# A change to a kernel

A Trainium2 kernel in raw Bass. Each change is traced through the code before it is run; then its result is given, and at the end why.

## The inputs

From the reference program:

~~~python
D_MODEL = 1024
BATCH = 1
SEQ = 256
DEPTH = 1
CHUNK = 64
Q_BLOCK = 128
ATT_HEADS = 8
ATT_HEAD_DIM = 64
ATT_WIDTH = ATT_HEADS * ATT_HEAD_DIM
IDX_HEADS = 8
IDX_DIM = 64
TOPK_MAX = 256
REL_BUCKETS = 32
REL_MAX_DIST = 1024
CONV_CH = 512
CONV_WIDTH = 31
N_BRANCH = 2
PEER_HEADS = 8
N_KEYS = 128
N_EXPERTS = N_KEYS * N_KEYS
PEER_QDIM = 256
PEER_HALF = PEER_QDIM // 2
PEER_TOPK = 16
PEER_TOKEN_BLOCK = 128
PLE_DIM = 256
EPS = 1e-6
IN_WIDTHS = (ATT_WIDTH, ATT_WIDTH, ATT_WIDTH, IDX_HEADS * IDX_DIM, IDX_DIM, IDX_HEADS, 2 * CONV_CH, N_BRANCH * D_MODEL)
IN_TOTAL = 3 * ATT_WIDTH + IDX_HEADS * IDX_DIM + IDX_DIM + IDX_HEADS + 2 * CONV_CH + N_BRANCH * D_MODEL
CTX_LEN = 256
GRID_W = 64
D_MIX = D_MODEL
D_CONV = D_MIX // 2
D_RWKV = D_MIX - D_CONV
RWKV_HEAD = 64
RWKV_HEADS = D_RWKV // RWKV_HEAD
W_LORA = 64
A_LORA = 64
G_LORA = 128
N_DIR = 2
D_FF = ((8 * D_MODEL // 3 + 127) // 128) * 128
PROJ = 3 * D_CONV + 3 * D_RWKV + W_LORA + A_LORA + G_LORA
def setup_inputs(seed=0):
    out = dict(first_inputs(seed))
    for name, value in second_inputs(seed + 1).items():
        if name != "x":
            out[name + "_2"] = value
    return out
def setup_inputs(seed=0):
    import zlib
    import numpy as np
    out = dict(_drawn_inputs(seed))
    spreads = {}
    factors = {'rel_bias': 3.026,
     'b_gate': 5.868,
     'q_norm_g': 3.935,
     'k_norm_g': 4.287,
     'conv_ln_b': 3.869,
     'ple_norm_g': 6.212,
     'ctx_2': 8.0,
     'c_ctx_2': 8.0,
     'ada_b_2': 4.541,
     'rw_w0_2': 3.631,
     'rw_w_up_2': 8.0,
     'rw_a0_2': 2.868,
     'rw_k_k_2': 24.172,
     'rw_k_a_2': 8.0,
     'rw_ln_g_2': 5.931,
     'rw_ln_b_2': 64.0,
     'ffn_conv_b_2': 40.77,
     'norm2_g_2': 3.113}
    for name, (base, spread) in spreads.items():
        noise = np.random.default_rng([zlib.crc32(name.encode()), seed]).standard_normal(out[name].shape)
        drawn = base * np.exp(spread * noise) if base else spread * noise
        out[name] = __import__('jax').numpy.asarray(drawn.astype(out[name].dtype))
    for name, factor in factors.items():
        out[name] = (out[name] * factor).astype(out[name].dtype)
    return out
~~~

## The kernel

This version passes the check below. Parts that the changes do not touch are left out, as marked.

~~~python
from contextlib import ExitStack
import math
import numpy as np
import concourse.bass as bass
from concourse import mybir
F32 = mybir.dt.float32
U32 = mybir.dt.uint32
ALU = mybir.AluOpType
ACT = mybir.ActivationFunctionType
AX_X = mybir.AxisListType.X
P = 128
T = 256
TB = T // P
D = 1024
DC = D // P
# ... lines 16 to 19 left out
CC = CONV_CH // P
# ... lines 21 to 23 left out
PH, NK, PK = 8, 128, 16
NSEL = PH * PK
QUARTERS = 4
# ... lines 27 to 43 left out
QUADS, QP = 4, 32
ADA_SLOTS = 4
WSLOTS = 2
ARENA = 35488
# ... lines 48 to 108 left out
def weight_tiles(dram):
# ... lines 110 to 112 left out
    def part(w, k0, kc, c0, n, at=0):
# ... lines 114 to 150 left out
def build(nc, dram, out_dram):
# ... lines 152 to 154 left out
    tile_at = {name: i for i, (name, _, _) in enumerate(tiles)}
    with ExitStack() as ctx:
        sems = {}
        def S(name):
            if name not in sems:
                sems[name] = ctx.enter_context(nc.semaphore(name))
            return sems[name]
# ... lines 162 to 165 left out
        class Steps:
            def __init__(self, eng, name):
                self.eng, self.sem, self.n = eng, S(name), 0
            def run(self, ins):
                ins.then_inc(self.sem, 1)
                self.n += 1
            def settle(self, behind=0):
                if self.n > behind:
                    self.eng.wait_ge(self.sem, self.n - behind)
            def link(self, ins):
                self.run(ins)
                self.settle()
# ... lines 178 to 185 left out
        modT = sb("mod", [P, 6 * DC, 2])
        scaleT = sb("mod_scale", [P, 3, DC])
        onemka = sb("onemka", [P, RC])
        arena = sb("arena", [P, ARENA])
        def K(name, p=P):
            at, n = KC[name]
            return const[0:p, at:at + n]
        def C(name, i=0, n=1):
            at = SC[name][0] + i
            return small[:, at:at + n]
        PS = whole(ctx.enter_context(nc.psum_tensor("psum", [P, 8, 512], F32)), [P, 8, 512])
        G = [PS[:, 2 * i:2 * i + 2, :].rearrange("p i n -> p (i n)") for i in range(2)]
        AUX = PS[:, 4:8, :]
        class Region:
            def __init__(self, at=0):
                self.at = at
            def take(self, n, dt=F32):
                a = arena[:, self.at:self.at + n]
                self.at += n
                assert self.at <= ARENA, self.at
                return a if dt == F32 else a.bitcast(dt)
# ... lines 207 to 209 left out
        sg = chunks(CC)
# ... lines 211 to 238 left out
        onehot = biasm[0:REL_BUCKETS, 3 * P:6 * P]
        relb = biasm[0:REL_BUCKETS, 6 * P:6 * P + AH]
# ... lines 241 to 247 stand in the diff
        dots, gelu, acts = [r.take(RING).rearrange("p (g n) -> p g n", n=GROUP) for _ in range(3)]
        diag = r.take(RING * QP).rearrange("p (g n) -> p g n", g=RING)
        rows = r.take(RING * 2 * D).rearrange("p (g n) -> p g n", g=RING)
        high = r.take(2 * D).rearrange("p (g n) -> p g n", g=2)
        quad_ring = ring[:, tile_at["ple_proj0"] % WSLOTS, 1024:4096].rearrange("p (g n) -> p g n", g=QUADS - 1)
# ... lines 253 to 256 left out
        gatebc = Region(after_mod).take(2 * D).rearrange("p (g n) -> p g n", g=2)
# ... lines 258 to 286 left out
        def scan_memory(full, r, free, beside=None):
# ... lines 288 to 322 left out
        class Split(Region):
            def take(self, n, dt=F32):
                if self.at < after_rows < self.at + n:
                    self.at = hold
                return Region.take(self, n, dt)
        r = Split(0)
        gup = r.take(512)
        x_m = scan_memory(True, r, [r.take(1024), r.take(1024)])
        cb = r.take(1024).rearrange("p (c t) -> p c t", c=RC)
# ... lines 332 to 337 stand in the diff
        facc = r.take(4 * T).rearrange("p (i t) -> p i t", i=4)
        fsil = r.take(4 * T).rearrange("p (i t) -> p i t", i=4)
        fgbc = r.take(D)
        assert r.at <= after_rows
        quad_last = Region(ctx_end).take(D)
# ... lines 343 to 346 left out
        x_m.tiles = ("x_k", "x_lora", "x_v")
        x_m.wide = [AUX[:, 2 * i:2 * i + 2, :].rearrange("p i n -> p (i n)") for i in range(2)]
        x_m.roots = x_m.wide[0]
        x_back = Scan()
        x_back.full, x_back.tiles, x_back.wide = x_m.full, x_m.tiles, x_m.wide
# ... lines 352 to 356 left out
        slot = [ring[:, tile_at[name] % WSLOTS, :].rearrange("p (i n) -> p i n", i=4) for name in ("x_cx", "x_cb")]
# ... lines 358 to 364 left out
        x_m.apart, ctx_m.apart, x_back.apart = False, False, True
# ... lines 366 to 368 left out
        def bc(ap, *shape):
            while len(ap.shape) < len(shape):
                ap = ap.unsqueeze(len(ap.shape))
            return ap.to_broadcast(list(shape))
        n_parts = [0, 0]
        landed_at = []
        for i, (_, _, parts) in enumerate(tiles):
# ... lines 376 to 397 left out
        def pe_tile(pe, name, buffer=True):
            i = tile_at[name]
            _, width, parts = tiles[i]
# ... lines 401 to 449 left out
        def act_norm(act, tag, src, dst, col, ready=(), gain=False):
# ... lines 451 to 456 left out
            nc.scalar.activation(stat[:, col + 2:col + 4], stat[:, col:col + 2], ACT.Sqrt, scale=1.0 / D,
                                 bias=K("eps")).then_inc(S("norm_root"), 1)
# ... lines 459 to 462 left out
        def dve_norm(dve, steps, tag, src, dst, col, gain=None, ready=()):
# ... lines 464 to 470 left out
            for b in range(TB) if gain is not None else (1,):
# ... lines 472 to 474 left out
                else:
                    ins = nc.vector.scalar_tensor_tensor(dst[:, b, :], src[:, b, :], r_, gain, ALU.mult, ALU.mult)
# ... lines 477 to 493 left out
        def copy_turned(eng, tag, banks, gain, shift, dst, odd, which=None):
# ... lines 495 to 512 left out
        ROOT_COLS = dict(n1=0, n2=8, n3=16, n4=32, n5=40, n6=48)
# ... lines 514 to 538 left out
        def act_squares(act, tag, b, i=None, junk=None):
            src = halves_of(xres, b, i)
            at = 1024 if b else 512
            junk = normed_flat[:, at:at + src.shape[-1]] if junk is None else junk
            nc.scalar.activation(junk, src, ACT.Square, accum_out=square_sum(tag, b, i or 0)).then_inc(S("norm_act"), 1)
# ... lines 544 to 548 left out
        def act_root(act, tag, b, whole_sum=False):
# ... lines 550 to 562 left out
            nc.scalar.activation(root_of(tag, b), square_sum(tag, b, 0 if whole_sum else 1), ACT.Sqrt, scale=1.0 / D,
                                 bias=bias).then_inc(S("norm_act"), 1)
# ... lines 565 to 568 left out
        def dve_squares(dve, tag, junk, i=1):
# ... lines 570 to 579 left out
                nc.vector.tensor_scalar(norm_diag[:, b, :], K("ident"), root_of(tag, b), None, ALU.mult).then_inc(
                    S("norm_dve"), 1)
# ... lines 582 to 615 left out
        def copy_chunks(eng, tag, gain, shift, odd):
            for c in range(odd, DC, 2):
# ... lines 618 to 624 left out
                else:
                    ins = nc.scalar.activation(actT[:, c, :], ps, ACT.Identity, scale=gain(c),
                                               bias=shift(c) if shift else 0.0)
# ... lines 628 to 636 left out
            pe_norm_tile(pe, "n1", "glu_g")
# ... lines 638 to 723 left out
                pe_tokens(pe, f"mix_out{i}", mixT)
        def act_first(act):
# ... lines 726 to 732 stand in the diff
            act_root(act, "n1", 1, whole_sum=True)
            act.wait_ge(S("small_in"), 16)
            copy_chunks(act, "n1", lambda c: C("attn_g", c), None, 0)
            act.wait_ge(S("c_in"), 16)
            nc.scalar.activation(silu_c, silu_c, ACT.Silu).then_inc(S("silu_c"), 1)
            act.wait_ge(S("const_rest"), 16)
            nc.scalar.activation(sg, feat(product(act, "glu_g")), ACT.Sigmoid).then_inc(freed("glu_g"), 1)
            for g, name in enumerate(("q", "k")):
                nc.scalar.copy(qk[:, 2 * g:2 * g + 2, :], toks(product(act, name))).then_inc(freed(name), 1)
            act.wait_ge(freed("k"), tile_at["k"] // 2 + 1)
            act.wait_ge(freed("q"), tile_at["q"] // 2 + 1)
            nc.scalar.activation(qksq, qk, ACT.Square).then_inc(S("qk_sq"), 1)
            nc.scalar.copy(vtok, toks(product(act, "v"))).then_inc(freed("v"), 1)
            act.wait_ge(S("toep_pe"), 1)
            nc.scalar.copy(toep, AUX[:, :, :].rearrange("p i (h t) -> p (i h) t", h=2)).then_inc(S("toep_cp"), 1)
            act.wait_ge(S("qk_ss"), 1)
            nc.scalar.activation(qks, qks, ACT.Sqrt, scale=1.0 / HD, bias=K("eps")).then_inc(S("qk_rt"), 1)
            nc.scalar.copy(qiT, feat(product(act, "qi"))).then_inc(freed("qi"), 1)
            out = product(act, "kiwi")
            nc.scalar.copy(kiT, out[:, 0:T])
            nc.scalar.copy(wi, out[:, 512:512 + TB * AH].rearrange("p (b n) -> p b n", b=TB)).then_inc(freed("kiwi"), 1)
            act.wait_ge(freed("kiwi"), tile_at["kiwi"] // 2 + 1)
            act.wait_ge(freed("qi"), tile_at["qi"] // 2 + 1)
            act.sem_inc(S("qi_cp"), 2)
            act.wait_ge(S("qk_t"), 1)
            nc.scalar.activation(qT, AUX[:, 0:2, :].rearrange("p i (c t) -> p (i c) t", t=T), ACT.Copy,
                                 scale=C("q_g")).then_inc(S("qT_cp"), 1)
# ... lines 760 to 765 left out
            def gates_of(i):
                ps = feat(product(act, f"gate{i}"))
                for c in range(4):
                    ins = nc.scalar.activation(gates[:, 4 * i + c, :], ps[:, c, :], ACT.Sigmoid,
                                               bias=C("b_gate", 4 * i + c))
                ins.then_inc(freed(f"gate{i}"), 1)
            gates_of(0)
# ... lines 773 to 779 stand in the diff
                                     bias=C("conv_ln_b", c)).then_inc(S("cvT_ok"), 1)
            for b in range(TB):
# ... lines 782 to 787 left out
                nc.scalar.copy(prT[:, 0:m, :], AUX[:, 0:m // 4, :].rearrange("p i (h t) -> p (i h) t", t=P)).then_inc(
                    S("pt_cp"), 1)
                act.wait_ge(S("av_pe"), b + 1)
                nc.scalar.copy(attT[:, :, b * P:(b + 1) * P],
                               AUX[:, 0, :].rearrange("p (c t) -> p c t", c=4)).then_inc(S("av_cp"), 1)
        def dve_first(dve, st):
# ... lines 794 to 801 left out
            mod = dve_modulation(dve, st)
# ... lines 803 to 807 left out
            dve.wait_ge(freed("glu_g"), tile_at["glu_g"] // 2 + 1)
            nc.vector.tensor_tensor(upad[:, :, TAPS - 1:], ps, sg, ALU.mult).then_inc(freed("glu_a"), 1)
# ... lines 810 to 833 left out
            for b in range(TB):
# ... lines 835 to 839 left out
                for s_ in range(1, AH):
                    w = wi[:, b, HEAD[s_]:HEAD[s_] + 1]
                    ins = nc.vector.scalar_tensor_tensor(score[:, 0:n], logit[:, s_, 0:n], w, score[:, 0:n],
# ... lines 843 to 914 left out
        def wait_freed(eng, name):
            eng.wait_ge(freed(name), tile_at[name] // 2 + 1)
        CONST_HEAD = KC["flip"][0]
        def sp_start(sp):
            sp.dma_start(xres, dram["x"].rearrange("(b p) d -> p b d", p=P)).then_inc(S("x_in"), 16)
            sp.dma_start(const[:, 0:CONST_HEAD], dram["const"][:, 0:CONST_HEAD]).then_inc(S("const_in"), 16)
            sp.dma_start(small[:, :], dram["small"]).then_inc(S("small_in"), 16)
        def pool_first(pool):
            pool.dma_start(relb, dram["rel_bias"]).then_inc(S("rel_in"), 16)
            pool.dma_start(onehot, dram["onehot"]).then_inc(S("rel_in"), 16)
# ... lines 925 to 928 left out
            pool.dma_start(toepf.rearrange("p (s t) -> p s t", s=AH), overlap).then_inc(S("rel_in"), 16)
            pool.dma_start(keysT, dram["keysT"]).then_inc(S("keys_in"), 16)
# ... lines 931 to 960 stand in the diff
        GROUPS = PER_TURN * TURNS
        SUMS = AUX[:, 0:2, :]
        SUM_READS = 3
        assert TURNS * RING == NSEL and RING % QUADS == 0 and GROUP * 2 == QUADS
        def rows_ahead(b, t, g):
            return t * RING + (NSEL * b + g * GROUP)
        def turn_slots(b, t, first=0, count=RING):
# ... lines 968 to 970 left out
        SELECT_PIECES = 10
        SELECT_EVERY = 8
# ... lines 973 to 1061 left out
        def act_queries(act):
# ... lines 1063 to 1071 left out
            copy_chunks(act, "n2", lambda c: C("ffn_g", c), None, 0)
            act.wait_ge(S("norm_dve"), norm_at("dve", "n2", "row1"))
            act.dma_start(normed_rows.rearrange("(b p) d -> p b d", p=P), normed).then_inc(S("normed_out"), 16)
# ... lines 1075 to 1081 stand in the diff
                    act.wait_ge(S("chunk_pe"), chunks_before("n2") + DC)
                    for half in range(2):
                        act_quad_tokens(act, half)
            for _ in act_select(act, 0, 0):
# ... lines 1086 to 1088 left out
        def act_query(act, i):
            nc.scalar.copy(qpT[:, 4 * i:4 * i + 4, :], feat(product(act, f"peer_q{i}"))).then_inc(freed(f"peer_q{i}"), 1)
        def act_scores(act, i):
            for b in range(TB):
                act.wait_ge(S("sc_pe"), TB * i + b + 1)
                nc.scalar.copy(sc[b][:, 4 * i:4 * i + 4, :],
                               AUX[:, score_bank(i, b), :].rearrange("p (g n) -> p g n", n=P)).then_inc(S("sc_cp"), 1)
# ... lines 1096 to 1110 left out
        def dve_queries(dve, st, mod):
# ... lines 1112 to 1115 left out
            copy_chunks(dve, "n2", lambda c: C("ffn_g", c), None, 1)
            dve.wait_ge(S("gbc_in"), 16)
            dve.wait_ge(S("chunk_pe"), chunks_before("n2") + DC)
            for b in range(TB):
                nc.vector.scalar_tensor_tensor(normed[:, b, :], xres[:, b, :], root_of("n2", b), gbc,
# ... lines 1121 to 1137 stand in the diff
            heads = range(quarter * PH // QUARTERS, (quarter + 1) * PH // QUARTERS)
            n_h = len(heads)
# ... lines 1140 to 1272 left out
        def pe_group(pe, b, t, g, count):
            pe.wait_ge(S("diag_ok"), rows_ahead(b, t, g) + count)
            for i in range(2):
                for k, pos, n, filled in turn_slots(b, t, g * GROUP, count):
                    first = isinstance(t, int) and t == 0 and k < QUADS
# ... lines 1278 to 1282 left out
        def groups_of_rows(eng, group, b, first, last):
            while first < last:
# ... lines 1285 to 1288 left out
                else:
# ... lines 1290 to 1295 left out
                    first = PER_TURN * end
# ... lines 1297 to 1304 left out
        def dve_rows_out(dve, b):
            dve.wait_ge(S("row_used"), NSEL * (b + 1))
# ... lines 1307 to 1314 left out
        def act_ple(act):
# ... lines 1316 to 1318 left out
            act_squares(act, "n3", 1, 0)
            act_first_half(act, "n3")
# ... lines 1321 to 1326 stand in the diff
            nc.scalar.activation(halves_of(sgate, 0, 1), toks(half_product(act, "ple_gate1", 0))[:, 0, :],
                                 ACT.Sigmoid).then_inc(S("ple_sig"), 1)
            act.wait_ge(S("ple_ok"), 1)
            for b in range(TB):
                act_squares(act, "n4", b, 0)
# ... lines 1332 to 1337 left out
        def dve_ple(dve, st):
            dve.wait_ge(S("sums_read"), SUM_READS * TB)
# ... lines 1340 to 1345 stand in the diff
            nc.vector.tensor_tensor(xres[:, :, cols], xres[:, :, cols], sgate[:, :, cols],
                                    ALU.add).then_inc(S("ple_ok"), 1)
            for b in range(TB):
# ... lines 1349 to 1351 left out
                    dve.wait_ge(S("ple_sig"), 1)
                g, x = halves_of(sgate, b, 1), halves_of(xres, b, 1)
# ... lines 1354 to 1360 stand in the diff
            act.wait_ge(S("dots_ok"), GROUPS)
            act_load(act, "pT", pT, dram["pT"].rearrange("(k p) t -> p k t", p=P))
        def act_ple_proj(act):
            for i in range(2):
# ... lines 1365 to 1390 stand in the diff
            act_load(sp, "lora", loraup, dram["lora_up"].rearrange("d p n -> p d n"))
            sp.wait_ge(S("sc_pe"), QUARTERS * TB)
            act_load(sp, "ctx", ctok, dram["ctx"].rearrange("(b p) d -> p b d", p=P))
        def act_ctx_norm(act):
            act_norm(act, "nc", ctok, cnormed, 24, ready=[("act_load", act_loaded("ctx"))])
        def dve_ctx_norm(dve, st):
            dve_norm(dve, st, "nc", ctok, cnormed, 24, ready=[("act_load", act_loaded("ctx"))])
        def modulated(norm):
            g, first, n, _ = NORMS[norm]
# ... lines 1400 to 1473 left out
        def dve_scan_common(dve, st, m, t):
            wait_freed(dve, m.tiles[0])
            if not m.full:
                product(dve, "ctx_lora")
            for c in range(RC):
                st.run(nc.vector.tensor_scalar(m.kk[:, c, :], m.k[:, c, :], C("k_k", c), None, ALU.mult))
            st.settle()
            nc.vector.tensor_tensor(m.e, m.kk, m.kk, ALU.mult).then_inc(S(t + "sq_kk"), 1)
            yield
            dve.wait_ge(S(t + "kk_pe"), 1)
            nc.vector.tensor_scalar(per_head, m.roots[:, 0:16], float(HD), 1e-24, ALU.mult, ALU.max).then_inc(S(t + "kk_dve"), 1)
            yield
            yield
            dve.wait_ge(S(t + "kk_rt"), 1)
            nc.vector.reciprocal(per_head, per_head).then_inc(S(t + "kk_dve"), 1)
            yield
            dve.wait_ge(S(t + "kk_pe"), 2)
            nc.vector.tensor_tensor(m.kk, m.kk, feat(m.roots), ALU.mult).then_inc(S(t + "kk_dve"), 1)
            dve.wait_ge(S(t + "kk_dve"), 3)
            dve.wait_ge(S(t + "vt_cp"), 1)
            yield
# ... lines 1495 to 1530 left out
        def act_direction(act, m, t, d):
# ... lines 1532 to 1544 left out
            for c in range(RC):
                ins = nc.scalar.activation(m.kd[:, c, :], m.b[:, c, :], ACT.Identity, scale=C("k_a", c),
                                           bias=onemka[:, c:c + 1])
# ... lines 1548 to 1563 left out
        def dve_direction(dve, st, m, t, d):
# ... lines 1565 to 1579 left out
            ins = nc.vector.tensor_tensor(by_chunk(m.y), bc(m.pc, P, RC * NCH, CH), by_chunk(m.cum), ALU.subtract)
            if d:
                st.link(ins)
                yield STEP
                ins = nc.vector.tensor_tensor(m.cum, m.y, m.L, ALU.add)
# ... lines 1585 to 1627 left out
        def pe_pair(pe, m, t, d, j):
            full, pair = m.full, 2 * d + j
# ... lines 1630 to 1648 left out
            row = lambda a: lambda g, c, q: a[half[g], q, chunk[c]]
# ... lines 1650 to 1700 left out
        def act_pair(act, m, t, d, j):
            full, pair = m.full, 2 * d + j
            sv_ = Solve(act, full)
            bk = banks_of(full)
            if pair:
                sv_.wait("pe", pair - 1, sv_.events["pe"][-1])
# ... lines 1707 to 1709 left out
            nc.scalar.copy(m.sX[:, :, :, 0:HD], m.atok[:, j, :].rearrange("p (q g n) -> p g q n", q=RC, g=2)).then_inc(
                sv_.sem("act"), 1)
            yield
            sv_.wait("pe", pair, "BV")
            nc.scalar.copy(m.sX[:, :, :, HD:P], heads_of(bk[2], 256)).then_inc(sv_.sem("act"), 1)
            for n in range(SOLVE_LEVELS - 1):
                if n == 1:
                    sv_.wait("dve", pair, "V0")
                if n < SOLVE_LEVELS - 2:
                    sv_.wait("pe", pair, f"ST{n}")
                    nc.scalar.copy(m.sAT[:, (n + 1) % 2], heads_of(bk[0], 0)).then_inc(sv_.sem("act"), 1)
                sv_.wait("pe", pair, f"S{n}")
                nc.scalar.copy(m.sA[:, (n + 1) % 2], heads_of(bk[1], 0)).then_inc(sv_.sem("act"), 1)
                yield
            yield
            sv_.wait("pe", pair, "X")
# ... lines 1726 to 1731 stand in the diff
            full, pair = m.full, 2 * d + j
            sv_ = Solve(dve, full)
            bk = banks_of(full)
            tj = slice(j * P, (j + 1) * P)
            each = lambda name: K(name).unsqueeze(1).unsqueeze(1).to_broadcast([P, 2, RC, CH])
            over_t, over_s, with_diag, minus = [each(x) for x in masks_of(d)]
            for event, dst, bank, mask in (("A", m.sA[:, 0], 1, over_s), ("AT", m.sAT[:, 0], 0, over_t),
                                           ("B", m.sB, 2, over_t)):
                sv_.wait("pe", pair, event)
                nc.vector.tensor_tensor(dst, heads_of(bk[bank], 0), mask, ALU.mult).then_inc(sv_.sem("dve"), 1)
            sv_.wait("dve", pair, "AT")
            nc.vector.tensor_tensor(m.sV, each("ident2"), m.sAT[:, 0], ALU.subtract).then_inc(sv_.sem("dve"), 1)
            if full:
                sv_.wait("pe", pair, "H")
# ... lines 1746 to 1749 left out
            for n in range(1, SOLVE_LEVELS):
                sv_.wait("pe", pair, f"V{n}")
                sv_.wait("dve", pair, f"V{n - 1}")
                nc.vector.tensor_tensor(m.sV, m.sV, heads_of(bk[2], 0), ALU.add).then_inc(sv_.sem("dve"), 1)
                yield
            sv_.wait("pe", pair, "X")
            nc.vector.tensor_copy(m.sX[:, 0], four_of(bk[1][:, 0, :])).then_inc(sv_.sem("dve"), 1)
            yield
            sv_.wait("pe", pair, "M")
            dst = by_chunks(m.MT, d, j)
            nc.vector.tensor_tensor(dst, dst, heads_of(PS[:, 0:2, :], 0), ALU.add).then_inc(sv_.sem("dve"), 1)
            if full:
# ... lines 1762 to 1769 left out
                else:
                    ins = nc.vector.tensor_tensor(dst, dst, src, ALU.add)
# ... lines 1772 to 1781 left out
        def pe_chain(pe, m, t):
            sv_ = Solve(pe, m.full)
            sv_.wait("dve", 3, sv_.events["dve"][-1])
            sv_.wait("act", 3, sv_.events["act"][-1])
            for step in range(NCH):
                for d in range(2):
                    pe.wait_ge(S(t + "hist"), 2 * step + d if step else 1)
                    for q in range(RC):
                        for g in range(2):
                            part = slice(64 * g, 64 * g + 64)
                            mm = nc.tensor.matmul(G[d][part, q * HD:(q + 1) * HD], m.MT[part, d, q, chunk_of(d, step), :],
                                                  m.hist[part, step % m.states, d, q, :], start=True, stop=True)
                            if q == RC - 1:
                                mm.then_inc(S(t + "chain"), 1)
                yield
# ... lines 1797 to 1830 left out
                        mm = nc.tensor.transpose(aux[2 + i % 2][:, at:at + P], cnormed[:, b, c * P:(c + 1) * P], K("ident"))
# ... lines 1832 to 1847 left out
        def act_ctx_in(act):
            act.wait_ge(S("mod_ok"), 1)
            act.wait_ge(S("tile_done"), tile_at["peer_q3"] + 1)
            gain, shift = modulated("ctx")
# ... lines 1852 to 1870 left out
        def dve_ctx_in(dve, st):
            dve.wait_ge(S("tile_done"), tile_at["peer_q3"] + 1)
            gain, shift = modulated("ctx")
# ... lines 1874 to 1879 left out
        def all_of(steps):
            for _ in steps:
                pass
# ... lines 1883 to 1928 left out
        def act_x_in(act):
            act_root(act, "n4", 0)
            act_root(act, "n4", 1)
            gain, shift = modulated("x1")
            copy_chunks(act, "n4", gain, shift, 0)
            def take(name, dst):
                nc.scalar.copy(dst, feat(product(act, name))).then_inc(freed(name), 1)
# ... lines 1936 to 1941 left out
            nc.scalar.copy(x_m.vtok, toks(x_m.wide[1])).then_inc(S("xvt_cp"), 1)
# ... lines 1943 to 1945 left out
            take("x_r", x_m.r)
            next(direction)
            take("x_cc", ucc[:, :, 1:T + 1])
            all_of(direction)
# ... lines 1950 to 1974 stand in the diff
                for c in range(RC):
                    w, src = C("short_w", 3 * c + tap), ucc[:, c, tap:tap + T]
                    st.settle(RC - 1)
# ... lines 1978 to 1985 left out
        def pe_y(pe):
            m = x_m
            pe.wait_ge(S("xhist"), 1 + 2 * NCH)
            for q in range(RC):
                for c in range(NCH):
                    at = q * T + c * CH
                    for d in range(2):
                        for g in range(2):
                            part = slice(64 * g, 64 * g + 64)
                            mm = nc.tensor.matmul(G[g][part, at:at + CH], m.hist[part, chunk_of(d, c), d, q, :],
                                                  m.Q[part, d, c // 2, q, (c % 2) * CH:(c % 2 + 1) * CH],
                                                  start=(d == 0), stop=(d == 1))
                            if q == RC - 1 and c == NCH - 1 and d == 1:
                                mm.then_inc(S("y_pe"), 1)
            pe.wait_ge(S("y_dve"), RC)
            head_means([aux[2], aux[3]], x_m.x, "heads_pe")
            pe.wait_ge(S("y_dve"), RC + 1)
            head_means([aux[0], aux[1]], m.yT, "heads_pe")
            pe.wait_ge(S("act_load"), act_loaded("gup"))
            pe.wait_ge(S("y_dve"), RC + 2)
            for c in range(RC):
                mm = nc.tensor.matmul(AUX[:, 2 + c // 2, (c % 2) * T:(c % 2 + 1) * T], gup[:, c * P:(c + 1) * P],
                                      x_m.lora[:, 1, :], start=True, stop=True)
# ... lines 2009 to 2026 left out
        def head_means(dst, src, name):
            flat = src.rearrange("p c t -> p (c t)")
            for i in range(2):
                mm = nc.tensor.matmul(dst[i], K("head_mean"), flat[:, 512 * i:512 * (i + 1)], start=True, stop=True)
# ... lines 2031 to 2037 stand in the diff
        def dve_bonus(st):
            m = x_m
            for c in range(RC):
                ins = nc.vector.scalar_tensor_tensor(m.x[:, c, :], m.r[:, c, :], C("r_k", c), m.k[:, c, :],
# ... lines 2042 to 2044 left out
        def act_y(act):
            act.wait_ge(S("gn_var"), 1)
            nc.scalar.activation(per_head, GV[:, 0:16], ACT.Sqrt, bias=K("gn_eps")).then_inc(S("gn_rt"), 1)
        def dve_y(dve, st):
            m = x_m
            for g in range(2):
                part = slice(64 * g, 64 * g + 64)
# ... lines 2052 to 2054 left out
            dve.sem_inc(S("y_dve"), 1)
# ... lines 2056 to 2072 left out
            st.settle()
            dve.wait_ge(S("heads_pe"), 3)
            nc.vector.tensor_tensor(mixed2[:, RC:, :], m.yT, AUX[:, 2:4, :].rearrange("p i (c t) -> p (i c) t", t=T),
# ... lines 2076 to 2082 stand in the diff
                                    gatebc[:, gate_:gate_ + 1, cols].to_broadcast([P, TB, 512]),
                                    ALU.mult).then_inc(freed(f"{name}0"), 1)
# ... lines 2085 to 2087 left out
            for b in range(TB):
                ins = nc.vector.tensor_tensor(tmp[:, b, :], toks(half_product(dve, f"{name}1", b))[:, b, :],
# ... lines 2090 to 2097 left out
        def pe_ff(pe):
# ... lines 2099 to 2105 left out
            for i in range(n_tiles - 2):
                w, _ = pe_tile(pe, f"down{i}", buffer=False)
# ... lines 2108 to 2114 left out
            late = []
            for i in (n_tiles - 2, n_tiles - 1):
                w, _ = pe_tile(pe, f"down{i}", buffer=False)
# ... lines 2118 to 2126 left out
        def act_ff(act):
# ... lines 2128 to 2135 left out
            gain, shift = modulated("x2")
# ... lines 2137 to 2139 left out
            for i in range(FC // 2):
# ... lines 2141 to 2148 left out
                for c in range(2):
                    nc.scalar.activation(fsil[:, at + c, :], facc[:, at + c, :], ACT.Silu,
                                         bias=C("ffn_b", 2 * i + c)).then_inc(S("fsil_ok"), 1)
        def dve_ff(dve, st):
# ... lines 2153 to 2155 left out
            gain, shift = modulated("x2")
# ... lines 2157 to 2159 left out
            for i in range(FC // 2):
# ... lines 2161 to 2179 left out
                ins = nc.vector.tensor_tensor(ffT[:, 2 * i:2 * i + 2, :], fsil[:, at:at + 2, :],
# ... lines 2181 to 2184 left out
        def dve_end(dve, st):
            def part(n, y, tmp, g, x):
# ... lines 2187 to 2218 left out
        def stage(pe=None, act=None, dve=None, pieces=1):
            order.append(("stage", dict(pe=pe, act=act, dve=dve), pieces))
        def scan_stages(m, t):
# ... lines 2222 to 2229 left out
            def direction(d):
                return dict(pe=lambda e: in_turns(pe_direction(e, m, t, d), (1, 0, 0, 0, 0, 0, 1, 0, 2)),
                            act=lambda e: in_turns(act_direction(e, m, t, d), (1, 1, 1, 2, 2, 0, 3, 0, 1)),
                            dve=lambda e, st: in_turns(dve_direction(e, st, m, t, d), (1, 1, 2, 1 + d, 2, 2, 2, 1, 1)),
                            pieces=9)
# ... lines 2235 to 2241 left out
        def select_stage(b, quarter):
            return dict(pe=lambda pe: pe_select(pe, b, quarter), act=lambda act: act_select(act, b, quarter), dve=lambda dve, st: dve_select(dve, st, b, quarter),
                        pieces=SELECT_PIECES)
        stage(pe=pe_project)
        stage(pe=pe_attention)
        stage(pe=pe_mix, act=act_first)
        stage(pe=pe_queries, act=act_queries, dve=lambda dve, st: dve_queries(dve, st, dve_first(dve, st)))
        stage(dve=select_stage(0, 0)["dve"])
        beside = [select_stage(b, q) for b in range(TB) for q in range(QUARTERS) if b or q]
        n_first = len(beside)
        pieces = [[] for _ in range(SELECT_EVERY * (n_first - 1) + SELECT_PIECES)]
# ... lines 2253 to 2259 left out
        early.append(dict(pe=pe_quads, act=act_quads, pieces=QUADS))
        turn = SELECT_EVERY * (SPREAD_BEFORE - 2) + SELECT_PIECES
        for f in early:
# ... lines 2263 to 2265 left out
            beside.append(f)
        assert turn <= len(pieces)
        for k in range(QUARTERS + 1):
            pieces[k].append((len(beside), k))
# ... lines 2270 to 2276 stand in the diff
                    pieces[-1].append((i, k))
                else:
                    pieces.append([(i, k)])
            pieces += [[]] * f.get("rest", 0)
        n_groups = TB * GROUPS
        pieces[GROUPS + 4].append((len(beside), 0))
        beside.append(dict(act=act_ple_load, pieces=1))
        pieces[-1].append((len(beside), 0))
        beside.append(dict(act=act_block0_squares, pieces=1))
        assert len(pieces) < n_groups, len(pieces)
        order.append(("beside", beside, pieces))
        stage(pe=pe_ple, act=act_ple, dve=dve_ple)
        stage(pe=pe_x_in, act=act_x_in, dve=dve_x_in)
        last = 2 + SOLVE_LEVELS
        for j, act_at, dve_at in ((0, range(5, last + 1), range(0, 6)), (1, range(0, 1), range(2, last + 1))):
            stage(pe=lambda pe, j=j: pe_pair(pe, x_m, "x", 0, j),
                  act=lambda act, j=j, at=act_at: woven(act_pair(act, x_m, "x", 0, j), back["act"], at),
                  dve=lambda dve, st, j=j, at=dve_at: woven(dve_pair(dve, st, x_m, "x", 0, j), back["dve"], at))
        stage(pe=lambda pe: back["pe"], act=lambda act: back["act"], dve=lambda dve, st: back["dve"])
# ... lines 2296 to 2302 stand in the diff
        def run_order(engine, call, rows_of, rows_end):
            for kind, *what in order:
                if kind == "stage":
                    functions, _ = what
# ... lines 2307 to 2310 left out
                beside, pieces = what
# ... lines 2312 to 2315 left out
                while turn < n_groups:
                    b, first = divmod(turn, GROUPS)
# ... lines 2318 to 2342 left out
        def _(sp):
# ... lines 2344 to 2347 left out
        def _(pe):
            run_order("pe", lambda f: f(pe), lambda b, i, j: pe_rows(pe, b, i, j), lambda b: None)
        @block.scalar
        def _(act):
            run_order("act", lambda f: f(act), lambda b, i, j: groups_of_rows(act, act_group, b, i, j), lambda b: None)
        @block.vector
        def _(dve):
            st = Steps(dve, "dve_steps")
            run_order("dve", lambda f: f(dve, st), lambda b, i, j: groups_of_rows(dve, dve_group, b, i, j),
                      lambda b: dve_rows_out(dve, b))
        @block.gpsimd
# ... lines 2359 to 2364 stand in the diff
    a = {k: np.ascontiguousarray(v) for k, v in inputs.items()}
    def cols(v):
# ... lines 2367 to 2414 left out
    dram = {k: nc.dram_tensor("in_" + k, v.shape, F32, kind="ExternalInput").ap() for k, v in arrays.items()}
# ... lines 2416 to 2419 left out
~~~

## The check

Each version is built for the chip and then run in the instruction-level simulator with its race detector on. The run must end, and the outputs must be finite and agree with the reference within bounds. A version can fail by a data race, a semaphore race, a deadlock, NaN or inf, wrong values, a read of memory that it has not written, or a refusal by the build. The simulator fills memory that was never written with NaN and refuses most reads of bytes that still belong to an earlier tile.

## Change 1, to the kernel above

~~~diff
--- before.py
+++ after.py
@@ -241,7 +241,7 @@
         adaw = r.take(ADA_SLOTS * D).rearrange("p (i k) -> p i k", i=ADA_SLOTS)
         assert r.at <= ARENA - 3072
         silu_c = normed
-        silu_0 = sg.rearrange("p c t -> p (c t)")
+        junk_0 = sg.rearrange("p c t -> p (c t)")
         r = Region()
         eidx = r.take(TB * NSEL, U32).rearrange("p (b n) -> p b n", b=TB)
         gate = r.take(TB * NSEL).rearrange("p (b n) -> p b n", b=TB)
@@ -332,6 +332,8 @@
         ucc = r.take(RC * (T + 2)).rearrange("p (c t) -> p c t", c=RC)
         mixed2 = actT
         x_end = r.at
+        late_w = arena[:, 8192:8192 + ADA_SLOTS * D].rearrange("p (i k) -> p i k", i=ADA_SLOTS)
+        late_c = Region(x_end).take(D)
         r = Region(0)
         ffT = r.take(FC * T).rearrange("p (c t) -> p c t", c=FC)
         img = r.take(4 * (GR + 2) * (GW + 2)).rearrange("p (i y x) -> p i y x", i=4, y=GR + 2)
@@ -726,7 +728,7 @@
             act.wait_ge(S("const_in"), 16)
             act_function("n1", ACT.Sqrt)
             act.wait_ge(S("x_in"), 16)
-            act_squares(act, "n1", 0, junk=silu_0)
+            act_squares(act, "n1", 0, junk=junk_0)
             act.wait_ge(S("rel_pe"), 1)
             nc.scalar.copy(hbias, AUX[0:AH, 0, 0:3 * P]).then_inc(S("rel_cp"), 1)
             act_root(act, "n1", 0, whole_sum=True)
@@ -773,7 +775,6 @@
             gates_of(1)
             act.wait_ge(S("cv_pe"), 2)
             nc.scalar.activation(lnr, AUX[:, 1, 0:T], ACT.Sqrt, bias=K("eps")).then_inc(S("cv_rt"), 1)
-            nc.scalar.copy(silu_0, silu_c[:, 0, :]).then_inc(S("silu_c"), 1)
             act.wait_ge(S("cv_dve"), 3)
             for c in range(CC):
                 nc.scalar.activation(cvT[:, c, :], ycv[:, c, :], ACT.Silu, scale=C("conv_ln_g", c),
@@ -931,30 +932,55 @@
             pool.dma_start(gbc, dram["ffn_norm_g"].partition_broadcast(P)).then_inc(S("gbc_in"), 16)
             pool.wait_ge(S("chunk_pe"), DC)
             pool.dma_start(silu_c.rearrange("p n k -> p (n k)"), dram["cc"].partition_broadcast(P)).then_inc(S("c_in"), 16)
-            for j in range(6 * DC):
+            pool_modulation(pool, range(2 * DC), adaw)
+        def pool_modulation(pool, which, slots):
+            for j in which:
                 if j >= ADA_SLOTS:
                     pool.wait_ge(S("ada_used"), j - ADA_SLOTS + 1)
-                pool.dma_start(adaw[:, j % ADA_SLOTS, :], dram["ada_wT"][j * P:(j + 1) * P, :]).then_inc(
+                pool.dma_start(slots[:, j % ADA_SLOTS, :], dram["ada_wT"][j * P:(j + 1) * P, :]).then_inc(
                     S(f"ada_in{j % ADA_SLOTS}"), 16)
+        def pool_late(pool):
+            pool.wait_ge(S("row_used"), TB * NSEL)
+            pool.dma_start(late_c, dram["cc"][0:D].partition_broadcast(P)).then_inc(S("c_in"), 16)
+            pool_modulation(pool, range(2 * DC, 6 * DC), late_w)
         def dve_modulation(dve, st):
             dve.wait_ge(S("silu_c"), 1)
-            for j in range(6 * DC):
-                if j == 2 * DC:
-                    dve.wait_ge(S("silu_c"), 2)
+            for j in range(2 * DC):
                 slot = j % ADA_SLOTS
                 dve.wait_ge(S(f"ada_in{slot}"), 16 * (j // ADA_SLOTS + 1))
-                both = j < 2 * DC
-                for n in range(2 if both else 1):
+                for n in range(2):
                     rest = (1.0, 0.0, ALU.mult, ALU.add, modT[:, j, n:n + 1])
-                    w, c = adaw[:, slot, :], silu_c[:, n, :] if both else silu_0
-                    if n == both:
+                    w, c = adaw[:, slot, :], silu_c[:, n, :]
+                    if n:
                         nc.vector.tensor_tensor_reduce(w, w, c, *rest).then_inc(S("ada_used"), 1)
                     else:
                         product_ = mixT[:, 4 * (j % 2):4 * (j % 2) + 4, :].rearrange("p c t -> p (c t)")
                         st.settle(1)
                         st.run(nc.vector.tensor_tensor_reduce(product_, w, c, *rest))
                     yield
+        def dve_late_modulation(dve, st):
+            dve.wait_ge(S("silu_c"), 2)
+            for j in range(2 * DC, 6 * DC):
+                slot = j % ADA_SLOTS
+                dve.wait_ge(S(f"ada_in{slot}"), 16 * (j // ADA_SLOTS + 1))
+                w = late_w[:, slot, :]
+                nc.vector.tensor_tensor_reduce(w, w, late_c, 1.0, 0.0, ALU.mult, ALU.add,
+                                               modT[:, j, 0:1]).then_inc(S("ada_used"), 1)
+                yield
+            dve.wait_ge(S("ada_used"), 6 * DC)
+            dve_scales(dve, st, slice(2 * DC, 6 * DC), 1, ("x2",))
+            yield
+        def dve_scales(dve, st, part, n, norms):
+            dst = modT[:, part, 0:n]
+            bias = C("ada_b", part.start, part.stop - part.start)
+            st.link(nc.vector.tensor_tensor(dst, dst, bc(bias, P, part.stop - part.start, n), ALU.add))
+            for norm in norms:
+                g, first, n, gain = NORMS[norm]
+                ins = nc.vector.scalar_tensor_tensor(scaleT[:, g, :], modT[:, first + DC:first + 2 * DC, n], 1.0,
+                                                     C(gain, 0, DC), ALU.add, ALU.mult)
+            ins.then_inc(S("mod_ok"), 1)
         normed_rows = nc.dram_tensor("normed_rows", (T, D), F32, kind="Internal").ap()
+        gate_vec = nc.dram_tensor("gate_rows", (2, D), F32, kind="Internal").ap()
         scratch = nc.dram_tensor("bias_rows", (AH, 3 * P), F32, kind="Internal").ap()
         PER_TURN = RING // GROUP
         TURNS = NSEL // RING
@@ -1075,7 +1101,7 @@
             for i in range(QUARTERS - 2):
                 act_query(act, i)
                 if i == 0:
-                    act.wait_ge(S("ada_used"), 6 * DC)
+                    act.wait_ge(S("ada_used"), 2 * DC)
                 act_scores(act, i)
                 if i == 0:
                     act.wait_ge(S("normed_out"), 16)
@@ -1121,17 +1147,9 @@
                                                ALU.mult, ALU.mult).then_inc(S("norm_dve"), 1)
             for _ in mod:
                 pass
-            dve.wait_ge(S("ada_used"), 6 * DC)
+            dve.wait_ge(S("ada_used"), 2 * DC)
             st.settle()
-            for part, n in ((slice(0, 2 * DC), 2), (slice(2 * DC, 6 * DC), 1)):
-                dst = modT[:, part, 0:n]
-                bias = C("ada_b", part.start, part.stop - part.start)
-                st.run(nc.vector.tensor_tensor(dst, dst, bc(bias, P, part.stop - part.start, n), ALU.add))
-            st.settle()
-            for g, first, n, gain in NORMS.values():
-                ins = nc.vector.scalar_tensor_tensor(scaleT[:, g, :], modT[:, first + DC:first + 2 * DC, n], 1.0,
-                                                     C(gain, 0, DC), ALU.add, ALU.mult)
-            ins.then_inc(S("mod_ok"), 1)
+            dve_scales(dve, st, slice(0, 2 * DC), 2, ("x1", "ctx"))
             st.run(nc.vector.tensor_scalar(onemka, C("k_a", 0, RC), -1.0, 1.0, ALU.mult, ALU.add))
             st.settle()
         def dve_select(dve, st, b, quarter):
@@ -1321,6 +1339,8 @@
             act_root(act, "n3", 0, whole_sum=True)
             act_root(act, "n3", 1)
             copy_chunks(act, "n3", lambda c: C("ple_g", c), None, 0)
+            act.wait_ge(S("c_in"), 32)
+            nc.scalar.activation(late_c, late_c, ACT.Silu).then_inc(S("silu_c"), 1)
             act_function("ple", ACT.Sigmoid)
             nc.scalar.activation(sgate[:, :, 0:512], toks(product(act, "ple_gate0")), ACT.Sigmoid).then_inc(
                 freed("ple_gate0"), 1)
@@ -1340,6 +1360,8 @@
             dve_squares(dve, "n3", normed_flat[:, 0:512])
             dve_diagonals(dve, "n3")
             copy_chunks(dve, "n3", lambda c: C("ple_g", c), None, 1)
+            late["mod"] = dve_late_modulation(dve, st)
+            late_dots(8)
             cols = slice(0, 512)
             wait_freed(dve, "ple_gate0")
             st.link(nc.vector.tensor_tensor(sgate[:, :, cols], pproj[:, :, cols], sgate[:, :, cols], ALU.mult))
@@ -1354,7 +1376,6 @@
                 st.link(nc.vector.tensor_tensor(g, halves_of(pproj, b, 1), g, ALU.mult))
                 nc.vector.tensor_tensor(x, x, g, ALU.add).then_inc(S("ple_ok"), 1)
         def pe_ple(pe):
-            pe.wait_ge(S("gatebc_ok"), 2)
             pe_norm_tile(pe, "n3", "ple_gate0", tokens=True)
             pe_tokens(pe, "ple_gate1", actT)
         def act_ple_load(act):
@@ -1365,26 +1386,12 @@
                 nc.scalar.copy(pproj[:, :, 512 * i:512 * (i + 1)], toks(product(act, f"ple_proj{i}"))).then_inc(
                     freed(f"ple_proj{i}"), 1)
                 yield
-            for g in range(2):
-                act.wait_ge(S("gatebc_pe"), g + 1)
-                nc.scalar.copy(gatebc[:, g, :], gate_bank(g)).then_inc(S("gatebc_ok"), 1)
-                yield
         def pe_ple_proj(pe):
             pe.wait_ge(S("cdone"), 1)
             pe.wait_ge(S("act_load"), act_loaded("pT"))
             for i in range(2):
                 pe_tokens(pe, f"ple_proj{i}", pT)
                 yield
-            pe.wait_ge(S("mod_ok"), 1)
-            for g, first in enumerate((2 * DC, 5 * DC)):
-                wait_freed(pe, f"ple_proj{g}")
-                for c in range(DC):
-                    mm = nc.tensor.matmul(gate_bank(g)[:, c * P:(c + 1) * P],
-                                          modT[:, first + c, 0:1].to_broadcast([P, P]), K("ident"), start=True, stop=True)
-                mm.then_inc(S("gatebc_pe"), 1)
-                yield
-        def gate_bank(g):
-            return G[tile_at[f"ple_proj{g}"] % 2]
         NORMS = dict(x1=(0, 0, 0, "norm1_g"), ctx=(1, 0, 1, "norm1_g"), x2=(2, 3 * DC, 0, "norm2_g"))
         def sp_ctx(sp):
             wait_freed(sp, "mix_out1")
@@ -1726,6 +1733,8 @@
             nc.scalar.copy(m.sX[:, 1], four_of(bk[1][:, 1, :])).then_inc(sv_.sem("act"), 1)
             yield
             sv_.wait("dve", pair, "M")
+            if full and pair == 0:
+                act.wait_ge(S("ada_used"), 6 * DC)
             nc.scalar.copy(by_chunks(m.N, d, j), heads_of(PS[:, 0:2, :], 256)).then_inc(sv_.sem("act"), 1)
             yield
         def dve_pair(dve, st, m, t, d, j):
@@ -1950,25 +1959,33 @@
             next(back["act"])
             take("x_cb", cb)
             act_load(act, "gup", gup, dram["g_up"])
+        late = {}
+        def late_dots(n):
+            for _ in range(n):
+                next(late["mod"], None)
         def dve_x_in(dve, st):
             dve.wait_ge(S("ple_ok"), 3)
             dve_squares(dve, "n4", normed_flat[:, 0:512])
             dve_diagonals(dve, "n4")
             gain, shift = modulated("x1")
             copy_chunks(dve, "n4", gain, shift, 1)
+            late_dots(6)
             st.run(nc.vector.memset(ucc[:, :, 0:1], 0.0))
             st.run(nc.vector.memset(ucc[:, :, T + 1:T + 2], 0.0))
-            all_of(dve_scan_common(dve, st, x_m, "x"))
+            for _ in dve_scan_common(dve, st, x_m, "x"):
+                late_dots(3)
             direction = whole_pieces(dve_direction(dve, st, x_m, "x", 0))
             back["dve"] = dve_direction(dve, st, x_back, "x", 1)
             for _ in range(3):
                 next(direction)
+                late_dots(2)
             ps = feat(product(dve, "x_cx"))
             wait_freed(dve, "x_cc")
             u = ucc[:, :, 1:T + 1]
             nc.vector.tensor_tensor(u, u, ps, ALU.mult).then_inc(freed("x_cx"), 1)
             wait_freed(dve, "x_cx")
             all_of(direction)
+            all_of(late["mod"])
             st.settle()
             acc = x_m.yT
             for tap in (0, 1, 2):
@@ -2031,7 +2048,21 @@
             mm.then_inc(S(name), 1)
         GV = G[1 - tile_at["rw_out0"] % 2]
         def pe_chain_x(pe):
-            all_of(pe_chain(pe, x_m, "x"))
+            steps = pe_chain(pe, x_m, "x")
+            next(steps)
+            pe.wait_ge(S("mod_ok"), 2)
+            nc.tensor.transpose(AUX[0:4 * DC, 0, 0:P], modT[:, 2 * DC:6 * DC, 0], K("ident")).then_inc(S("gates_turned"), 1)
+            all_of(steps)
+        def act_gates(act):
+            act.wait_ge(S("gates_turned"), 1)
+            nc.scalar.copy(late_c[0:4 * DC, 0:P], AUX[0:4 * DC, 0, 0:P]).then_inc(S("gates_turned"), 1)
+            act.wait_ge(S("gates_turned"), 2)
+            for g, row in enumerate((0, 3 * DC)):
+                act.dma_start(gate_vec[g].rearrange("(c p) -> c p", p=P), late_c[row:row + DC, 0:P]).then_inc(
+                    S("gate_io"), 16)
+            act.wait_ge(S("gate_io"), 32)
+            act.dma_start(gatebc.rearrange("p g n -> p (g n)"),
+                          gate_vec.rearrange("g n -> (g n)").partition_broadcast(P)).then_inc(S("gate_io"), 16)
         def dve_chain_x(dve, st):
             m = x_m
             all_of(dve_chain(dve, st, m, "x"))
@@ -2076,7 +2107,7 @@
                                     ALU.mult).then_inc(S("rw_ok"), 1)
             add_gated(dve, st, "rw_out", 0, [m.cum, m.L])
         def add_gated(dve, st, name, gate_, temps):
-            dve.wait_ge(S("gatebc_ok"), 2)
+            dve.wait_ge(S("gate_io"), 48)
             tmp = temps[0].rearrange("p c t -> p (c t)").rearrange("p (b n) -> p b n", b=TB)
             cols = slice(0, 512)
             nc.vector.tensor_tensor(tmp, toks(product(dve, f"{name}0")),
@@ -2270,7 +2301,7 @@
         beside.append(dict(pe=pe_late_queries, act=act_late_queries, pieces=QUARTERS + 1))
         n_first = len(beside)
         beside += scan
-        beside += [dict(pe=pe_ple_proj, act=act_ple_proj, pieces=4)]
+        beside += [dict(pe=pe_ple_proj, act=act_ple_proj, pieces=2)]
         for i, f in enumerate(beside[n_first:], n_first):
             for k in range(f["pieces"]):
                 if k in f.get("joined", ()):
@@ -2296,7 +2327,7 @@
         for j in range(TB):
             stage(pe=lambda pe, j=j: pe_pair(pe, x_back, "x", 1, j), act=lambda act, j=j: act_pair(act, x_back, "x", 1, j),
                   dve=lambda dve, st, j=j: woven(dve_pair(dve, st, x_back, "x", 1, j), dve_bonus(st), range(2, 2 + RC) if j == 0 else ()))
-        stage(pe=pe_chain_x, dve=dve_chain_x)
+        stage(pe=pe_chain_x, act=act_gates, dve=dve_chain_x)
         stage(pe=pe_y, act=act_y, dve=dve_y)
         stage(pe=pe_ff, act=act_ff, dve=dve_ff)
         stage(act=act_end, dve=dve_end)
@@ -2359,6 +2390,7 @@
         def _(pool):
             pool_first(pool)
             pool_rows(pool)
+            pool_late(pool)
 def kernel(**inputs):
     from concourse import bacc
     from concourse.bass_utils import run_bass_kernel_spmd
~~~

### Trace

1. Hunks in order.
- `silu_0` is renamed `junk_0`.
- New arena views: `late_w` (words 8192 to 12287) and `late_c` (D words at `x_end`).
- The copy into `silu_0` is removed from `act_first`.
- Pool modulation is split: j=0..15 into `adaw`, j=16..47 into `late_w` after the rows.
- DVE modulation is split likewise, and `dve_scales` is factored out. `gate_vec` is a DRAM scratch.
- The `ada_used` waits drop from 48 to 16.
- `act_ple` applies Silu to `late_c`, and `dve_ple` starts the late generator.
- The gate matmuls, `gatebc_pe`, `gatebc_ok` and `gate_bank` are removed.
- ACT waits for `ada_used` 48 before writing `m.N` in pair 0.
- `dve_x_in` interleaves late dots.
- `pe_chain_x` transposes modT columns into AUX bank 0. `act_gates` copies them out and bounces them through DRAM into `gatebc`.
- `add_gated` waits `gate_io` 48, the piece count goes from 4 to 2, and `pool_late` is added.

2. Pool slots, first part. j=0..3 need no wait; j=4 waits `ada_used` 1; j=15 waits 12. Late part: j=16 waits 13 and j=19 waits 16, both reachable from the first 16 increments. j=20 waits 17, which is the DVE read of late slot 0; j=47 waits 44. DVE at j=16 waits `ada_in0` 16*(4+1)=80, the fifth load of slot 0; at j=47 it waits `ada_in3` 192, the twelfth. Each slot has one DMA in flight, so no partial count of 16 can satisfy a wait. This agrees.

3. `c_in` and `silu_c`. The second `c_in` DMA is issued after `row_used` 256, and ACT waits 32 before `activation(late_c, late_c, ACT.Silu)`. That gives `silu_c` 2, and the DVE waits 2 before its first late dot. ACT reaches it in `act_ple`, after the rows, while Pool waits on nothing later before it issues that DMA. No cycle appears. `cc[0:D]` is the first half of what `silu_c[:, 0, :]` held, so the vector is the right one.

4. Generator counts. The early generator has 16*2=32 yields, formerly 64. Would an unguarded `next(mod)` in the omitted `dve_first` lines run out? Those lines are left out. The late generator has 33 yields: 8 in `dve_ple`, 6, then 3 per scan piece and 2 for each of three direction pieces, guarded by `next(..., None)`, then `all_of`. Nothing can be left over.

5. `dve_scales`. The first call covers columns 0..15 with n=2, links the add, then writes the x1 and ctx gains: `mod_ok` 1. The second covers columns 16..47 with n=1 after `ada_used` 48, links, then writes x2: `mod_ok` 2. The broadcast [P,32,1] fits. Does `act_ff` read x2 scales too early? ACT has waited `gates_turned` 1, which PE raises after `mod_ok` 2. The DVE waits `gate_io` 48, further down the same chain. Both reads are ordered.

6. `late_w` against the x scan memory. ACT's first write of N is held by `act.wait_ge(S("ada_used"), 6 * DC)`. Whether another array written in `act_x_in` or `dve_direction` lies in words 8192..12287, or something live at `x_end`, depends on `scan_memory` lines left out. The printed lines show no overlap beyond N.

7. Removed block. The `gatebc_ok` wait in `pe_ple` guarded ACT's reads of the gate banks, and the matmuls that filled them go too. Projection banks still have their `freed` increments. `pieces=2` matches two yields in each of the two projection generators.

8. Transpose legality. The input is modT[:, 16:48, 0], 128 partitions by 32 with a step of two fp32; the output is [32,128] fp32 at partition 0 in bank 4 of PSUM. Rows 0..7 are gate 1 and rows 24..31 are columns 40..47, that is 5*DC. `late_c[row:row + DC, 0:P]` with row 0 and 24 picks both. The ACT copy takes 32 partitions into SBUF, raises `gates_turned` to 2, and ACT waits for it before its DMAs. The two stores are complete at `gate_io` 32, before the reload; 48 means the reload has landed. The Trainium skill's DMA page demands exactly such a completion wait for a DMA reading what another wrote. The values come out right.

9. AUX bank 0 before the transpose. `next(steps)` makes PE wait for the last DVE and ACT events of pair 3, so earlier readers of the pair banks are done. The remaining chain matmuls write G (banks 0 to 3), away from bank 4.

10. AUX bank 0 after the transpose. Reader: `nc.scalar.copy(late_c[0:4 * DC, 0:P], AUX[0:4 * DC, 0, 0:P])`. Next writer: `head_means([aux[0], aux[1]], m.yT, "heads_pe")` in `pe_y`. The definition of `aux` is left out; its use beside `AUX[:, 2 + c // 2, ...]` and the DVE's read of `AUX[:, 2:4]` indicates that aux[i] is AUX[:, i, :]. What makes PE wait for the ACT copy?
- `gates_turned` 2 is awaited only by ACT.
- `gate_io` is awaited by ACT and by DVE in `add_gated`, after the y work.
- PE's own waits up to that matmul are `xhist` counts, `y_dve` RC and `y_dve` RC+1.

11. Following those waits back. The chain stage formerly had only PE and DVE functions, so `xhist` comes from DVE answering PE. `dve_chain_x` holds only the chain. The first RC counts of `y_dve` fit the RC bonus instructions, and RC+1 is `dve.sem_inc(S("y_dve"), 1)` after moving G into `m.yT`; three lines there are left out. ACT's next act is `act_y`, which waits `gn_var`. A variance needs the mean, so that comes after the aux[0] matmul. The DVE therefore has no visible reason to wait on ACT before RC+1. `act_load` for gup is awaited only after this matmul, and its DMA was issued back in `act_x_in`.

12. In time, ACT's copy probably finishes while three further chain steps run, so values may well be right. But only timing separates the read from the write: same bank, quadrant 0, columns 0..127. The Trainium skill's PSUM page says to guard PSUM by semaphore per bank and quadrant. The printed lines contain no such edge.

13. `gatebc` and `late_c` later. The DMA overwrites `gatebc` after `gate_io` 32; DVE reads after 48. ACT rewrites `late_c` only after `mod_ok` 2, by which time the DVE dots have completed. Both are ordered.

14. Weighing. Arithmetic, slots and semaphore counts hold, and no deadlock shows. The likeliest first fault is the unordered pair on AUX bank 0, ACT's read of the turned gates against PE's mean matmul, on every schedule if the omitted DVE lines carry no wait on ACT. The `late_w` placement is a second possible race. The forecast is a data race.

Verdict before the run: it fails with a data race (chance of passing: 37 in 100).

### Result

The version failed with a data race.

~~~text
PsumBankConflict: PSUM bank conflict (core 0): PE WRITE(psum) and the earlier Activation READ(psum) both use PSUM bank 4, partitions 0-31, and nothing orders them: the earlier instruction is Activation instruction #967 and engine PE is only synchronized with Activation instructions through #966.
Prior Instruction I-8379 : ACT TensorCopy wait:S[gates_turned]>=1 out=[dt.float32@arena_set+34096:[[35488, 32], [1, 128]]] in=[dt.float32@psum_set+2048:[[4096, 32], [1, 128]]]  update:S[gates_turned]++1
Current Instruction I-5921 :  PE Matmult wait:S[y_dve]>=5 out=[dt.float32@psum_set+2048:[[4096, 128], [1, 512]]] in=[dt.float32@arena_set+31016:[[35488, 128], [1, 512]], dt.float32@const_set+642:[[2586, 128], [1, 128]]] start_tensor_calc=True stop_tensor_calc=True tile_size=(128, 128) tile_position=(0, 0) 
~~~

## Trying a fix

Steps 10 and 11 found this pair: I-8379 is the gate copy out of bank 4, I-5921 the aux[0] mean matmul behind `y_dve` 5, with PE synchronized only through Activation #966. Before that matmul PE needs `gates_turned` 2, which only ACT awaits.

~~~diff
--- before.py
+++ after.py
@@ -2018,4 +2018,5 @@
             head_means([aux[2], aux[3]], x_m.x, "heads_pe")
             pe.wait_ge(S("y_dve"), RC + 1)
+            pe.wait_ge(S("gates_turned"), 2)
             head_means([aux[0], aux[1]], m.yT, "heads_pe")
             pe.wait_ge(S("act_load"), act_loaded("gup"))
~~~

The ACT copy itself raises `gates_turned` from 1 to 2, so the wait puts its read of bank 4 before the matmul. The copy needs only the transpose, which PE has already issued in the chain stage, so no cycle arises, and no count changes. The remaining risk is a second fault behind the first, in the late `gatebc` reload or the placement of `late_c`; the printed waits cover both, so a pass is expected. Chance of passing: 86 in 100.

The patched version passed the check.

The run confirms that `gates_turned` 2 ahead of the second `head_means` orders the pair; the patched version was not run on a chip. The patch cures the fault and gives up only the overlap of the ACT copy with that mean matmul and the PE work queued behind it. No other printed place needs the edge. The forecast's "the printed waits cover both" goes too far: the placement of `late_c` rests partly on left-out lines.

## Why change 1 failed

The deciding rule comes from the message and the Trainium skill's PSUM page: accesses of two engines to one bank and quadrant need a semaphore between them, whichever columns they touch.

Before the change the chain stage had no ACT function and no transpose into `AUX`, so no ACT read stood there for the mean matmul to pass.

On a chip nothing enforces the order: an overlap raises `PSUM_COLLISION` and spoils the read, and a late read takes means for gates.

The trace in hindsight. The forecast was right. Step 10 decided it, by listing who awaits `gates_turned` 2; step 11 followed PE's waits back to DVE. The slot counts (80, 192, 44), the 32 and 33 yields and rows 0..7 and 24..31 recount correctly. One sentence in step 3 is false: `cc[0:D]` is the first half of `cc` and the whole of what was loaded into `silu_c[:, 0, :]`, not the first half of it. Its conclusion that the vector is the right one stands. The last sentence of step 6 is too broad beyond the arrays that the step names: by the printed `take` calls `rows` also reaches into words 8192 to 12287, and `pool_late` waits for `row_used` 256 before it loads there.

Steps 10 and 11 rested on left-out lines for `aux` and for DVE's waits; the message confirms the bank and the missing ACT edge. Step 6 left the placement of `late_w` and `late_c` open, and step 14 kept `late_w` as a second possible race. The patched version has the same placement and ran clean in the simulator, and so did the early generator's 32 yields doubted in step 4.

To carry over. When a change gives an engine a new access to a PSUM bank, find the next access of another engine to the same bank and quadrant, read or write, and check that a chain of waits and increments leads to it from the completion of the first; a wait on the first engine that is passed on to no other engine does not order them.
